# Moving the first input-projection weight loads, their staging buffer and their semaphores from the input-norm phase into the mixers phase

A Trainium2 kernel in raw Bass, reviewed for correctness before it was run.

## The reference

~~~python
import jax, jax.numpy as jnp
from jax import lax
import numpy as np
D_MODEL = 1024
BATCH = 1
SEQ = 1024
DEPTH = 1
D_MIX = D_MODEL
N_MIXERS = 4
GROUP_WIDTH = D_MIX // N_MIXERS
HEAD_DIM = 64
EPS = 1e-6
MASK_VALUE = -1e30
FOX_HEADS = GROUP_WIDTH // HEAD_DIM
FOX_BLOCK = 128
SSD_HEADS = GROUP_WIDTH // HEAD_DIM
SSD_GROUPS = 2
SSD_STATE = 64
SSD_CONV = 4
SSD_CHUNK = 128
SSD_CONV_DIM = GROUP_WIDTH + 2 * SSD_GROUPS * SSD_STATE
GLA_HEADS = 4
GLA_KEY_DIM = GROUP_WIDTH // 2
GLA_HEAD_K = GLA_KEY_DIM // GLA_HEADS
GLA_HEAD_V = GROUP_WIDTH // GLA_HEADS
GLA_GATE_RANK = 16
GLA_TAU = 16.0
GLA_CHUNK = 64
HGRN_HEADS = 4
HGRN_EXPAND = 64
HGRN_FDIM = HGRN_HEADS * HGRN_EXPAND
HGRN_HEAD_V = GROUP_WIDTH // HGRN_HEADS
HGRN_CHUNK = 16
N_MEM = 256
XA_HEADS = 4
XA_HEAD_DIM = D_MODEL // XA_HEADS
D_FF = 256 * ((8 * D_MODEL // 3 + 255) // 256)
FFN_CONV = 3
IN_SPLITS = (
    GROUP_WIDTH, GROUP_WIDTH, GROUP_WIDTH, FOX_HEADS,
    GROUP_WIDTH, SSD_CONV_DIM, SSD_HEADS,
    GLA_KEY_DIM, GLA_KEY_DIM, GROUP_WIDTH, GLA_GATE_RANK, GROUP_WIDTH,
    HGRN_FDIM, HGRN_FDIM, GROUP_WIDTH, GROUP_WIDTH,
)
D_IN = sum(IN_SPLITS)
kernel_name = 'hybrid_fox_ssd_gla_hgrn2_block'
def rms_norm(x, w):
    xf = x.astype(jnp.float32)
    y = xf * lax.rsqrt(jnp.mean(xf * xf, axis=-1, keepdims=True) + EPS)
    return (y * w.astype(jnp.float32)).astype(x.dtype)
def split_columns(t, sizes):
    cuts = np.cumsum(np.asarray(sizes))[:-1].tolist()
    return jnp.split(t, cuts, axis=-1)
def causal_depthwise_conv(x, w, bias):
    k_width, c = w.shape
    y = lax.conv_general_dilated(
        x, w[:, None, :].astype(x.dtype), window_strides=(1,), padding=((k_width - 1, 0),),
        dimension_numbers=('NWC', 'WIO', 'NWC'), feature_group_count=c)
    return y + bias.astype(y.dtype)
def scan_chunk_states(d_state, decay):
    def step(s, inp):
        ds, g = inp
        return s * g + ds, s
    s0 = jnp.zeros_like(d_state[:, 0])
    _, s_in = lax.scan(step, s0, (jnp.moveaxis(d_state, 1, 0), jnp.moveaxis(decay, 1, 0)))
    return jnp.moveaxis(s_in, 0, 1)
def chunked_gated_linear_attention(q, k, v, log_decay, chunk):
    b, t, h, dk = q.shape
    dv = v.shape[-1]
    n = t // chunk
    f32 = jnp.float32
    q = q.astype(f32).reshape(b, n, chunk, h, dk)
    k = k.astype(f32).reshape(b, n, chunk, h, dk)
    v = v.astype(f32).reshape(b, n, chunk, h, dv)
    g_cs = jnp.cumsum(log_decay.astype(f32).reshape(b, n, chunk, h, dk), axis=2)
    q_dec = q * jnp.exp(g_cs)
    k_inv = k * jnp.exp(-g_cs)
    k_end = k * jnp.exp(g_cs[:, :, -1:] - g_cs)
    causal = jnp.tril(jnp.ones((chunk, chunk), bool))
    att = jnp.where(causal, jnp.einsum('bnihd,bnjhd->bnhij', q_dec, k_inv), 0.0)
    o = jnp.einsum('bnhij,bnjhv->bnihv', att, v)
    d_state = jnp.einsum('bnjhd,bnjhv->bnhdv', k_end, v)
    s_in = scan_chunk_states(d_state, jnp.exp(g_cs[:, :, -1])[..., None])
    o = o + jnp.einsum('bnihd,bnhdv->bnihv', q_dec, s_in)
    return o.reshape(b, t, h, dv)
def forgetting_attention(q, k, v, f_logit, q_norm, k_norm, o_norm):
    b, t, _ = q.shape
    q = rms_norm(q.reshape(b, t, FOX_HEADS, HEAD_DIM), q_norm)
    k = rms_norm(k.reshape(b, t, FOX_HEADS, HEAD_DIM), k_norm)
    v = v.reshape(b, t, FOX_HEADS, HEAD_DIM)
    cum_log_f = jnp.cumsum(jax.nn.log_sigmoid(f_logit.astype(jnp.float32)), axis=1)
    cum_log_f = jnp.transpose(cum_log_f, (0, 2, 1))
    scale = HEAD_DIM ** -0.5
    pos = jnp.arange(t)
    outs = []
    for start in range(0, t, FOX_BLOCK):
        end = start + FOX_BLOCK
        logits = jnp.einsum('bqhd,bkhd->bhqk', q[:, start:end], k[:, :end]).astype(jnp.float32) * scale
        logits = logits + cum_log_f[:, :, start:end, None] - cum_log_f[:, :, None, :end]
        causal = pos[start:end, None] >= pos[None, :end]
        probs = jax.nn.softmax(jnp.where(causal, logits, MASK_VALUE), axis=-1)
        outs.append(jnp.einsum('bhqk,bkhd->bqhd', probs.astype(v.dtype), v[:, :end]))
    o = rms_norm(jnp.concatenate(outs, axis=1), o_norm)
    return o.reshape(b, t, GROUP_WIDTH)
def ssd_chunked_scan(x, dt, a, bm, cm):
    b, t, h, p = x.shape
    n = t // SSD_CHUNK
    rep = h // bm.shape[2]
    cs = (b, n, SSD_CHUNK)
    bh = jnp.repeat(bm.astype(jnp.float32), rep, axis=2).reshape(*cs, h, SSD_STATE)
    ch = jnp.repeat(cm.astype(jnp.float32), rep, axis=2).reshape(*cs, h, SSD_STATE)
    xdt = (x * dt[..., None]).reshape(*cs, h, p)
    a_cs = jnp.cumsum((dt * a).reshape(*cs, h), axis=2)
    causal = jnp.tril(jnp.ones((SSD_CHUNK, SSD_CHUNK), bool))[:, :, None]
    seg = a_cs[:, :, :, None, :] - a_cs[:, :, None, :, :]
    decay = jnp.where(causal, jnp.exp(jnp.where(causal, seg, 0.0)), 0.0)
    scores = jnp.einsum('bnihs,bnjhs->bnijh', ch, bh) * decay
    y = jnp.einsum('bnijh,bnjhp->bnihp', scores, xdt)
    to_end = jnp.exp(a_cs[:, :, -1:, :] - a_cs)
    d_state = jnp.einsum('bnjhs,bnjhp->bnhps', bh * to_end[..., None], xdt)
    s_in = scan_chunk_states(d_state, jnp.exp(a_cs[:, :, -1, :])[..., None, None])
    y = y + jnp.einsum('bnihs,bnhps->bnihp', ch * jnp.exp(a_cs)[..., None], s_in)
    return y.reshape(b, t, h, p)
def mamba2_mixer(z, xbc, dt_raw, conv_w, conv_b, dt_bias, a_log, d_skip, g_norm):
    b, t, _ = z.shape
    f32 = jnp.float32
    xbc = jax.nn.silu(causal_depthwise_conv(xbc, conv_w, conv_b))
    xs, bm, cm = split_columns(xbc, (GROUP_WIDTH, SSD_GROUPS * SSD_STATE, SSD_GROUPS * SSD_STATE))
    xs = xs.reshape(b, t, SSD_HEADS, HEAD_DIM).astype(f32)
    dt = jax.nn.softplus(dt_raw.astype(f32) + dt_bias.astype(f32))
    a = -jnp.exp(a_log.astype(f32))
    y = ssd_chunked_scan(xs, dt, a, bm.reshape(b, t, SSD_GROUPS, SSD_STATE),
                         cm.reshape(b, t, SSD_GROUPS, SSD_STATE))
    y = y + xs * d_skip.astype(f32)[:, None]
    y = y.reshape(b, t, GROUP_WIDTH) * jax.nn.silu(z.astype(f32))
    y = rms_norm(y.reshape(b, t, SSD_GROUPS, GROUP_WIDTH // SSD_GROUPS),
                 g_norm.reshape(SSD_GROUPS, GROUP_WIDTH // SSD_GROUPS))
    return y.reshape(b, t, GROUP_WIDTH).astype(z.dtype)
def gla_mixer(q, k, v, gate_lr, r, w_gate_up, b_gate, o_norm):
    b, t, _ = q.shape
    log_alpha = jax.nn.log_sigmoid((gate_lr @ w_gate_up + b_gate).astype(jnp.float32)) / GLA_TAU
    shp = (b, t, GLA_HEADS, GLA_HEAD_K)
    o = chunked_gated_linear_attention(q.reshape(shp) * GLA_HEAD_K ** -0.5, k.reshape(shp),
                                       v.reshape(b, t, GLA_HEADS, GLA_HEAD_V), log_alpha.reshape(shp), GLA_CHUNK)
    o = rms_norm(o, o_norm).reshape(b, t, GROUP_WIDTH)
    return (o * jax.nn.silu(r.astype(jnp.float32))).astype(q.dtype)
def hgrn2_mixer(q, f_logit, inp, g, lower_bound, o_norm):
    b, t, _ = q.shape
    z = f_logit.astype(jnp.float32)
    lb = lower_bound.astype(jnp.float32)
    log_f = jnp.log(lb + (1.0 - lb) * jax.nn.sigmoid(z))
    one_minus_f = (1.0 - lb) * jax.nn.sigmoid(-z)
    shp = (b, t, HGRN_HEADS, HGRN_EXPAND)
    o = chunked_gated_linear_attention(q.reshape(shp), one_minus_f.reshape(shp),
                                       inp.reshape(b, t, HGRN_HEADS, HGRN_HEAD_V), log_f.reshape(shp), HGRN_CHUNK)
    o = rms_norm(o, o_norm).reshape(b, t, GROUP_WIDTH)
    return (o * jax.nn.silu(g.astype(jnp.float32))).astype(q.dtype)
def memory_cross_attention(h, mem_n, w_q, w_kv, w_o, q_norm, k_norm):
    b, t, _ = h.shape
    m = mem_n.shape[1]
    q = rms_norm((h @ w_q).reshape(b, t, XA_HEADS, XA_HEAD_DIM), q_norm)
    k, v = jnp.split(mem_n @ w_kv, 2, axis=-1)
    k = rms_norm(k.reshape(b, m, XA_HEADS, XA_HEAD_DIM), k_norm)
    v = v.reshape(b, m, XA_HEADS, XA_HEAD_DIM)
    logits = jnp.einsum('bthd,bmhd->bhtm', q, k).astype(jnp.float32) * XA_HEAD_DIM ** -0.5
    probs = jax.nn.softmax(logits, axis=-1).astype(v.dtype)
    o = jnp.einsum('bhtm,bmhd->bthd', probs, v).reshape(b, t, D_MODEL)
    return o @ w_o
def conv_glu_ffn(h, w_up, conv_w, conv_b, w_down):
    gate, val = jnp.split(h @ w_up, 2, axis=-1)
    gate = causal_depthwise_conv(gate, conv_w, conv_b)
    return (jax.nn.silu(gate) * val) @ w_down
def setup_inputs(seed: int = 0) -> dict:
    key = jax.random.key(seed)
    ks = iter(jax.random.split(key, 48))
    f32 = jnp.float32
    L = DEPTH
    def nrm(shape, scale):
        return jax.random.normal(next(ks), shape, f32) * scale
    def gain(shape):
        return 1.0 + nrm(shape, 0.02)
    def unif(shape, lo, hi):
        return jax.random.uniform(next(ks), shape, f32, lo, hi)
    x = nrm((BATCH, SEQ, D_MODEL), 1.0)
    mem = nrm((BATCH, N_MEM, D_MODEL), 1.0)
    ln_mix = gain((L, D_MODEL))
    w_in = nrm((L, D_MODEL, D_IN), D_MODEL ** -0.5)
    w_out = nrm((L, D_MIX, D_MODEL), D_MIX ** -0.5)
    fox_f_bias = unif((L, FOX_HEADS), 1.0, 4.0)
    fox_qn = gain((L, HEAD_DIM))
    fox_kn = gain((L, HEAD_DIM))
    fox_on = gain((L, HEAD_DIM))
    ssd_conv_w = nrm((L, SSD_CONV, SSD_CONV_DIM), SSD_CONV ** -0.5)
    ssd_conv_b = nrm((L, SSD_CONV_DIM), 0.02)
    dt0 = jnp.exp(unif((L, SSD_HEADS), float(np.log(1e-3)), float(np.log(1e-1))))
    ssd_dt_bias = dt0 + jnp.log(-jnp.expm1(-dt0))
    ssd_a_log = jnp.log(unif((L, SSD_HEADS), 1.0, 16.0))
    ssd_d = gain((L, SSD_HEADS))
    ssd_norm = gain((L, GROUP_WIDTH))
    gla_w_g2 = nrm((L, GLA_GATE_RANK, GLA_KEY_DIM), GLA_GATE_RANK ** -0.5)
    gla_b_g2 = nrm((L, GLA_KEY_DIM), 0.02)
    gla_norm = gain((L, GLA_HEAD_V))
    hgrn_lb_logits = nrm((L, HGRN_FDIM), 0.5)
    hgrn_norm = gain((L, HGRN_HEAD_V))
    ln_xattn = gain((L, D_MODEL))
    mem_norm = gain((D_MODEL,))
    xa_wq = nrm((L, D_MODEL, D_MODEL), D_MODEL ** -0.5)
    xa_wkv = nrm((L, D_MODEL, 2 * D_MODEL), D_MODEL ** -0.5)
    xa_wo = nrm((L, D_MODEL, D_MODEL), D_MODEL ** -0.5)
    xa_qn = gain((L, XA_HEAD_DIM))
    xa_kn = gain((L, XA_HEAD_DIM))
    ln_ffn = gain((L, D_MODEL))
    ffn_w_up = nrm((L, D_MODEL, 2 * D_FF), D_MODEL ** -0.5)
    ffn_conv_w = nrm((L, FFN_CONV, D_FF), FFN_CONV ** -0.5)
    ffn_conv_b = nrm((L, D_FF), 0.02)
    ffn_w_down = nrm((L, D_FF, D_MODEL), D_FF ** -0.5)
    return {
        'x': x, 'mem': mem, 'ln_mix': ln_mix, 'w_in': w_in, 'w_out': w_out,
        'fox_f_bias': fox_f_bias, 'fox_qn': fox_qn, 'fox_kn': fox_kn, 'fox_on': fox_on,
        'ssd_conv_w': ssd_conv_w, 'ssd_conv_b': ssd_conv_b, 'ssd_dt_bias': ssd_dt_bias,
        'ssd_a_log': ssd_a_log, 'ssd_d': ssd_d, 'ssd_norm': ssd_norm,
        'gla_w_g2': gla_w_g2, 'gla_b_g2': gla_b_g2, 'gla_norm': gla_norm,
        'hgrn_lb_logits': hgrn_lb_logits, 'hgrn_norm': hgrn_norm,
        'ln_xattn': ln_xattn, 'mem_norm': mem_norm, 'xa_wq': xa_wq, 'xa_wkv': xa_wkv,
        'xa_wo': xa_wo, 'xa_qn': xa_qn, 'xa_kn': xa_kn,
        'ln_ffn': ln_ffn, 'ffn_w_up': ffn_w_up, 'ffn_conv_w': ffn_conv_w,
        'ffn_conv_b': ffn_conv_b, 'ffn_w_down': ffn_w_down,
    }
def reference(x, mem, ln_mix, w_in, w_out, fox_f_bias, fox_qn, fox_kn, fox_on,
              ssd_conv_w, ssd_conv_b, ssd_dt_bias, ssd_a_log, ssd_d, ssd_norm,
              gla_w_g2, gla_b_g2, gla_norm, hgrn_lb_logits, hgrn_norm,
              ln_xattn, mem_norm, xa_wq, xa_wkv, xa_wo, xa_qn, xa_kn,
              ln_ffn, ffn_w_up, ffn_conv_w, ffn_conv_b, ffn_w_down):
    mem_n = rms_norm(mem, mem_norm)
    s = jax.nn.softmax(hgrn_lb_logits.astype(jnp.float32), axis=0)
    lower_bounds = jnp.concatenate([jnp.zeros_like(s[:1]), jnp.cumsum(s[1:], axis=0)], axis=0)
    lower_bounds = jnp.clip(lower_bounds, 0.0, 1.0 - 1e-6)
    for l in range(DEPTH):
        h = rms_norm(x, ln_mix[l])
        (fq, fk, fv, ff, sz, sxbc, sdt, gq, gk, gv, ga, gr, hq, hf, hi, hg) = split_columns(h @ w_in[l], IN_SPLITS)
        y_fox = forgetting_attention(fq, fk, fv, ff + fox_f_bias[l], fox_qn[l], fox_kn[l], fox_on[l])
        y_ssd = mamba2_mixer(sz, sxbc, sdt, ssd_conv_w[l], ssd_conv_b[l], ssd_dt_bias[l],
                             ssd_a_log[l], ssd_d[l], ssd_norm[l])
        y_gla = gla_mixer(gq, gk, gv, ga, gr, gla_w_g2[l], gla_b_g2[l], gla_norm[l])
        y_hgrn = hgrn2_mixer(hq, hf, hi, hg, lower_bounds[l], hgrn_norm[l])
        mixed = jnp.concatenate([y_fox.astype(x.dtype), y_ssd.astype(x.dtype),
                                 y_gla.astype(x.dtype), y_hgrn.astype(x.dtype)], axis=-1)
        x = x + mixed @ w_out[l]
        x = x + memory_cross_attention(rms_norm(x, ln_xattn[l]), mem_n, xa_wq[l], xa_wkv[l],
                                       xa_wo[l], xa_qn[l], xa_kn[l])
        x = x + conv_glu_ffn(rms_norm(x, ln_ffn[l]), ffn_w_up[l], ffn_conv_w[l], ffn_conv_b[l], ffn_w_down[l])
    return x
_drawn_inputs = setup_inputs
def setup_inputs(seed=0):
    import zlib
    import numpy as np
    out = dict(_drawn_inputs(seed))
    spreads = {}
    factors = {'fox_qn': 6.85,
     'fox_kn': 7.451,
     'fox_on': 7.083,
     'ssd_conv_b': 5.288,
     'ssd_d': 8.0,
     'ssd_norm': 6.986,
     'gla_b_g2': 8.0,
     'gla_norm': 8.0,
     'hgrn_norm': 8.0,
     'ln_xattn': 8.0,
     'mem_norm': 8.0,
     'xa_qn': 8.0,
     'xa_kn': 8.0,
     'ln_ffn': 5.084,
     'ffn_conv_b': 6.63}
    for name, (base, spread) in spreads.items():
        noise = np.random.default_rng([zlib.crc32(name.encode()), seed]).standard_normal(out[name].shape)
        drawn = base * np.exp(spread * noise) if base else spread * noise
        out[name] = __import__('jax').numpy.asarray(drawn.astype(out[name].dtype))
    for name, factor in factors.items():
        out[name] = (out[name] * factor).astype(out[name].dtype)
    return out
~~~

## The kernel before

This version passed the check below.

Parts that the change does not touch are left out, as marked.

~~~python
from contextlib import ExitStack
import concourse.bass as bass
from concourse import mybir
F32 = mybir.dt.float32
F32R = mybir.dt.float32r
ACT = mybir.ActivationFunctionType
ALU = mybir.AluOpType
AX = mybir.AxisListType
P = 128
D = 1024
T = 1024
KT = D // P
NT = T // P
NW = 512
EPS = 1e-6
LN_EXP = "natural_log_exp_and_others"
N_MEM = 256
XA_HEADS = 4
XA_DIM = D // XA_HEADS
D_FF = 2816
NF = D_FF // P
class Phase:
    done = None
    def __init__(self, nc, name):
        self.nc, self.name, self.sems = nc, name, []
        self.stack, self.inner, self.sem_stack = ExitStack(), ExitStack(), ExitStack()
    def __enter__(self):
        return self
    def sem(self, s):
        one = self.sem_stack.enter_context(self.nc.semaphore(f"{self.name}_{s}"))
        self.sems.append(one)
        return one
    def sb(self, s, shape, dtype=F32):
        return self.stack.enter_context(self.nc.sbuf_tensor(f"{self.name}_{s}", shape, dtype))
    def ps(self, s, shape):
        return self.stack.enter_context(self.nc.psum_tensor(f"{self.name}_{s}", shape, F32))
    def clear_done(self, pool):
        for one in Phase.done.sems if Phase.done else ():
            pool.sem_clear(one)
    def clears(self, block):
        if Phase.done:
            @block.gpsimd
            def _(pool):
                self.clear_done(pool)
    def __exit__(self, *error):
        self.inner.__exit__(*error)
# ... lines 47 to 51 left out
    def finish(nc):
        with nc.Block() as block:
            Phase.done.clears(block)
        Phase.done.sem_stack.close()
        Phase.done = None
def split_matmuls(pe, out, hi_w, lo_w, hi_x, lo_x, first, last):
    pe.matmul(out, hi_w, hi_x, start=first, stop=False)
    pe.matmul(out, hi_w, lo_x, start=False, stop=False)
    return pe.matmul(out, lo_w, hi_x, start=False, stop=last)
def norm_block(nc, name, cst, XR, HH, HL, LNB, tiles, x_loaded, parameters_loaded, zero_weights, first_weights):
    n = len(tiles)
    with Phase(nc, name) as ph, ExitStack() as ctx:
        sem = ph.sem
        XS = ctx.enter_context(nc.sbuf_tensor(f"{name}_xs", [P, 2, D], F32))
        SQ = ctx.enter_context(nc.sbuf_tensor(f"{name}_sq", [P, D], F32))
        SS = ctx.enter_context(nc.sbuf_tensor(f"{name}_ss", [P, n], F32))
        LG = ctx.enter_context(nc.sbuf_tensor(f"{name}_lg", [P, n], F32))
        RS = ctx.enter_context(nc.sbuf_tensor(f"{name}_rs", [P, n], F32))
        tr_bank = [ctx.enter_context(nc.psum_tensor(f"{name}_tr{i}", [P, 4, P], F32)) for i in range(4)]
        squared, logged, rstd_ready, scaled, transposed, hi_ready, lo_ready = (
            sem(s) for s in ("squared", "logged", "rstd", "scaled", "transposed", "hi", "lo"))
        block = ctx.enter_context(nc.Block())
        @block.gpsimd
        def _(pool):
            zero_weights(pool)
            ph.clear_done(pool)
        @block.sync
        def _(sp):
            first_weights(sp)
            sp.wait_ge(parameters_loaded, 64)
        @block.scalar
        def _(act):
            act.preload_act_table_set(LN_EXP)
            def stats(i):
                act.wait_ge(x_loaded[i], 32 if i == 0 else 16)
                act.activation(SQ[:], XR[:, tiles[i], :], ACT.Square, accum_out=SS[:, i:i + 1]).then_inc(squared, 1)
                act.wait_ge(squared, i + 1)
                act.activation(LG[:, i:i + 1], SS[:, i:i + 1], ACT.Ln, scale=1.0 / D,
                               bias=cst["eps"]).then_inc(logged, 1)
                act.wait_ge(logged, i + 1)
                act.activation(RS[:, i:i + 1], LG[:, i:i + 1], ACT.Exp, scale=-0.5).then_inc(rstd_ready, 1)
            stats(0)
            for i in range(n):
                if i + 1 < n:
                    stats(i + 1)
                for g in range(2):
                    u = 2 * i + g
                    act.wait_ge(transposed, u + 1)
                    act.activation(HH[:, 4 * g:4 * g + 4, i * P:(i + 1) * P], tr_bank[u % 4][:], ACT.Copy)\
                       .then_inc(hi_ready, 1)
        @block.vector
        def _(dve):
            def scale(i):
                if i == 0:
                    dve.wait_ge(x_loaded[0], 32)
                dve.wait_ge(rstd_ready, i + 1)
                if i >= 2:
                    dve.wait_ge(transposed, 2 * (i - 1))
                dve.scalar_tensor_tensor(XS[:, i % 2, :], XR[:, tiles[i], :], RS[:, i:i + 1], LNB,
                                         ALU.mult, ALU.mult).then_inc(scaled, 1)
            scale(0)
            for i in range(n):
                if i + 1 < n:
                    scale(i + 1)
                for g in range(2):
                    u = 2 * i + g
                    dve.wait_ge(hi_ready, u + 1)
                    dve.tensor_tensor(HL[:, 4 * g:4 * g + 4, i * P:(i + 1) * P], tr_bank[u % 4][:],
                                      HH[:, 4 * g:4 * g + 4, i * P:(i + 1) * P], ALU.subtract).then_inc(lo_ready, 1)
        @block.tensor
        def _(pe):
# ... lines 123 to 132 left out
def token_major_product(nc, name, HH, HL, w, n_tok, chunks, evac):
    RAW, PART = 4, 3
    steps = [(c, k) for c in range(chunks) for k in range(KT)]
    with Phase(nc, name) as ph, ExitStack() as ctx:
        sem = ph.sem
        WR = ctx.enter_context(nc.sbuf_tensor(f"{name}_wr", [P, RAW, NW], F32))
        WH = ctx.enter_context(nc.sbuf_tensor(f"{name}_wh", [P, PART, NW], F32R))
        WL = ctx.enter_context(nc.sbuf_tensor(f"{name}_wl", [P, PART, NW], F32R))
        bank = [ctx.enter_context(nc.psum_tensor(f"{name}_acc{i}", [P, NW], F32)) for i in range(8)]
# ... lines 142 to 155 left out
        def _(sp):
            for s, (c, k) in enumerate(steps):
                if s >= RAW:
                    sp.wait_ge(w_lo, s - RAW + 1)
                sp.dma_start(WR[:, s % RAW, :], w[k * P:(k + 1) * P, c * NW:(c + 1) * NW])\
                  .then_inc(w_loaded[s % RAW], 16)
        @block.scalar
        def _(act):
            act.preload_act_table_set(LN_EXP)
            ev["act_start"](act)
            for s in range(len(steps)):
                act.wait_ge(w_loaded[s % RAW], 16 * (s // RAW + 1))
                if s >= PART:
                    wait_step(act, s - PART)
                act.activation(WH[:, s % PART, :], WR[:, s % RAW, :], ACT.Copy).then_inc(w_hi, 1)
                if s == 3:
                    ev["act_early"](act)
# ... lines 173 to 200 left out
def residual_product_norm(nc, name, cst, XR, HH, HL, w, ln, n_norm, XS, LNB, presplit=None, x_dram=None):
    RAW = 4
    with Phase(nc, name) as ph:
        sem = ph.sem
        WR = ph.sb("wr", [P, RAW, NW])
        WH, WL = ph.sb("wh", [P, KT, NW], F32R), ph.sb("wl", [P, KT, NW], F32R)
        SS, LG, RS = ph.sb("ss", [P, NT]), ph.sb("lg", [P, NT]), ph.sb("rs", [P, NT])
# ... lines 208 to 218 left out
        def _(sp):
            sp.dma_start(LNB, ln.partition_broadcast(P)).then_inc(ln_loaded, 16)
            for s in range(2 * KT):
                c, k = divmod(s, KT)
                if s >= RAW:
                    sp.wait_ge(w_lo, s - RAW + 1)
                sp.dma_start(WR[:, s % RAW, :], w[k * P:(k + 1) * P, c * NW:(c + 1) * NW])\
                  .then_inc(w_loaded[s % RAW], 16)
        @block.scalar
        def _(act):
            act.preload_act_table_set(LN_EXP)
            for s in range(2 * KT):
                if presplit is not None and s < KT:
                    act.activation(HH[:, s, :], presplit[:, s, :], ACT.Copy).then_inc(src_hi, 1)
                if s == KT and x_dram is not None:
                    act.wait_ge(src_lo, KT)
                    act.dma_start(XR[:], x_dram.rearrange("(t p) d -> p t d", p=P)).then_inc(x_loaded, 16)
                act.wait_ge(w_loaded[s % RAW], 16 * (s // RAW + 1))
                if s >= KT:
                    act.wait_ge(row_done, s - KT + 1)
                act.activation(WH[:, s % KT, :], WR[:, s % RAW, :], ACT.Copy).then_inc(w_hi, 1)
            def stats(i):
                act.wait_ge(added, NT + i + 1)
                if i >= 2:
                    act.wait_ge(transposed, 2 * (i - 1))
                act.activation(XS[:, i % 2, :], XR[:, i, :], ACT.Square, accum_out=SS[:, i:i + 1]).then_inc(squared, 1)
                act.wait_ge(squared, i + 1)
                act.activation(LG[:, i:i + 1], SS[:, i:i + 1], ACT.Ln, scale=1.0 / D,
                               bias=cst["eps"]).then_inc(logged, 1)
                act.wait_ge(logged, i + 1)
                act.activation(RS[:, i:i + 1], LG[:, i:i + 1], ACT.Exp, scale=-0.5).then_inc(rstd_ready, 1)
# ... lines 250 to 259 left out
        def _(dve):
            def weight_lo(s):
                if presplit is not None and s < KT:
                    dve.wait_ge(src_hi, s + 1)
                    dve.tensor_tensor(HL[:, s, :], presplit[:, s, :], HH[:, s, :], ALU.subtract).then_inc(src_lo, 1)
                dve.wait_ge(w_hi, s + 1)
                dve.tensor_tensor(WL[:, s % KT, :], WR[:, s % RAW, :], WH[:, s % KT, :], ALU.subtract)\
# ... lines 267 to 273 left out
            if x_dram is not None:
                dve.wait_ge(x_loaded, 16)
            add(0, 0)
            weight_lo(2 * KT - 1)
# ... lines 278 to 297 left out
        def _(pe):
            def row(c, k, t):
                tok = slice(t * P, (t + 1) * P)
                return split_matmuls(pe, bank[t][:], HH[:, k, tok], HL[:, k, tok], WH[:, k, :], WL[:, k, :],
# ... lines 302 to 336 left out
def head_norm_evac(nc, name, cst, OUT, n_tok, w_norm, scale, KN, wk_norm):
    HPC = NW // XA_DIM
    def make(ctx, sem, bank, bank_done, evacuated):
        n = n_tok * 2
        sb = lambda s, shape: ctx.enter_context(nc.sbuf_tensor(f"{name}_{s}", shape, F32))
        WB, WS, WK, SQ = (sb(s, [P, XA_DIM]) for s in ("wb", "ws", "wk", "sqv"))
        SS, LG, RS = (sb(s, [P, n, HPC]) for s in ("ss", "lg", "rs"))
        KSS, KLG, KRS = (sb(s, [P, 2, XA_HEADS]) for s in ("kss", "klg", "krs"))
        w_loaded, w_scaled, squared, logged, rstd = (sem(s) for s in ("nw", "nws", "sq", "lg", "rs"))
        k_squared, k_logged, k_rstd, k_normed = (sem(s) for s in ("ksq", "klg", "krs", "kn"))
        def act_start(eng):
            eng.dma_start(WB[:], w_norm.partition_broadcast(P)).then_inc(w_loaded, 16)
            eng.dma_start(WK[:], wk_norm.partition_broadcast(P)).then_inc(w_loaded, 16)
        def act_keys(eng):
            for t in range(2):
                for h in range(XA_HEADS):
                    eng.activation(SQ[:], KN[:, t, h * XA_DIM:(h + 1) * XA_DIM], ACT.Square,
                                   accum_out=KSS[:, t, h:h + 1]).then_inc(k_squared, 1)
                    eng.wait_ge(k_squared, XA_HEADS * t + h + 1)
            eng.activation(KLG[:], KSS[:], ACT.Ln, scale=1.0 / XA_DIM, bias=cst["eps"]).then_inc(k_logged, 1)
            eng.wait_ge(k_logged, 1)
            eng.activation(KRS[:], KLG[:], ACT.Exp, scale=-0.5).then_inc(k_rstd, 1)
        def dve_keys(eng):
            eng.wait_ge(w_loaded, 32)
            eng.tensor_scalar(WS[:], WB[:], scale, None, ALU.mult).then_inc(w_scaled, 1)
            eng.wait_ge(w_scaled, 1)
# ... lines 363 to 367 left out
        def act(eng, c):
            for t in range(n_tok):
# ... lines 370 to 372 left out
                for h in range(HPC):
                    eng.activation(SQ[:], b[:, h * XA_DIM:(h + 1) * XA_DIM], ACT.Square,
                                   accum_out=SS[:, u, h:h + 1]).then_inc(squared, 1)
                    eng.wait_ge(squared, HPC * u + h + 1)
                eng.activation(LG[:, u, :], SS[:, u, :], ACT.Ln, scale=1.0 / XA_DIM, bias=cst["eps"]).then_inc(logged, 1)
                eng.wait_ge(logged, u + 1)
                eng.activation(RS[:, u, :], LG[:, u, :], ACT.Exp, scale=-0.5).then_inc(rstd, 1)
# ... lines 380 to 391 left out
def memory_attention_block(nc, cst, QN, KN, V, OH, OL):
    with Phase(nc, "xa") as ph, ExitStack() as ctx:
        sem = ph.sem
        sb = lambda s, shape: ctx.enter_context(nc.sbuf_tensor(f"xa_{s}", shape, F32))
        KTR = sb("ktr", [P, KT, N_MEM])
        QT = sb("qt", [P, 2, KT, P])
        PR = sb("pr", [P, 2, XA_HEADS, N_MEM])
        PT = sb("pt", [P, 2, 2, XA_HEADS, P])
        NM = sb("nm", [P, NT, XA_HEADS])
        SM = sb("sm", [P, NT, XA_HEADS])
        RI = sb("ri", [P, NT, XA_HEADS])
        ps = lambda s: ctx.enter_context(nc.psum_tensor(f"xa_{s}", [P, 4, P], F32))
# ... lines 404 to 538 left out
def ffn_block(nc, u, cst, XR, HH, HL, HALO, CW, CB, w_up, w_down, ln, out, stored):
    RAW, PART = 4, 3
    HT = T // 2
    NTH = HT // P
    UP = 2 * NF
    ITEMS = UP + 2 * NF
    with Phase(nc, f"ff{u}") as ph, ExitStack() as ctx:
        sem = ph.sem
        WR = ctx.enter_context(nc.sbuf_tensor(f"ff{u}_wr", [P, RAW, KT, P], F32))
        WH = ctx.enter_context(nc.sbuf_tensor(f"ff{u}_wh", [P, PART, KT, P], F32R))
        WL = ctx.enter_context(nc.sbuf_tensor(f"ff{u}_wl", [P, PART, KT, P], F32R))
        AH = ctx.enter_context(nc.sbuf_tensor(f"ff{u}_ah", [P, NF, HT], F32R))
        AX = ctx.enter_context(nc.sbuf_tensor(f"ff{u}_ax", [P, NF - 2 * KT, HT], F32R))
        XS = ctx.enter_context(nc.sbuf_tensor(f"ff{u}_xs", [P, 2, D], F32))
        LNB = ctx.enter_context(nc.sbuf_tensor(f"ff{u}_lnb", [P, D], F32))
        SS, LG, RS = (ctx.enter_context(nc.sbuf_tensor(f"ff{u}_{s}", [P, NTH], F32)) for s in ("ss", "lg", "rs"))
        G = ctx.enter_context(nc.sbuf_tensor(f"ff{u}_g", [P, HT + 2], F32))
        Y = XS[:, 0, :].rearrange("p (a b) -> p a b", b=HT)
        TH, AF = XS[:, 1, 0:HT], XS[:, 1, HT:2 * HT]
        bank = [ctx.enter_context(nc.psum_tensor(f"ff{u}_b{i}", [P, NW], F32)) for i in range(8)]
# ... lines 559 to 577 left out
        def _(sp):
            if u == 0:
                sp.dma_start(LNB[:], ln.partition_broadcast(P)).then_inc(ln_loaded, 16)
            for n in range(ITEMS):
                if n >= RAW:
# ... lines 583 to 586 left out
                else:
                    c, k = divmod(n - UP, NF)
                    src = w_down[k * P:(k + 1) * P, c * NW:(c + 1) * NW].rearrange("p (a b) -> p a b", b=P)
                sp.dma_start(part(WR, RAW, n), src).then_inc(w_loaded[n % RAW], 16)
            for c in range(2):
                for t in range(NTH):
# ... lines 593 to 597 left out
        def hi(act, n):
            if n >= ITEMS:
                return
            act.wait_ge(w_loaded[n % RAW], 16 * (n // RAW + 1))
            if n >= PART:
                act.wait_ge(item_done, n - PART + 1)
            act.activation(part(WH, PART, n), part(WR, RAW, n), ACT.Copy).then_inc(w_hi, 1)
        def lo(dve, n):
            if n >= ITEMS:
                return
            dve.wait_ge(w_hi, n + 1)
            dve.tensor_tensor(part(WL, PART, n), part(WR, RAW, n), part(WH, PART, n), ALU.subtract).then_inc(w_lo, 1)
        @block.scalar
        def _(act):
# ... lines 612 to 753 left out
NEG = -1e30
N_PAR = 7 + 4 + 10 + 4
OFF_FOX, OFF_FF = 0, 768
OFF_SZ, OFF_SX, OFF_DT = 772, 1028, 1540
OFF_GQ, OFF_GV, OFF_GA, OFF_GR = 1544, 1800, 2056, 2072
OFF_HQ = 2328
FOX_ITEMS = [OFF_FOX + P * j for j in range(6)]
SSD_ITEMS = [OFF_SZ + P * j for j in range(2)] + [OFF_SX + P * j for j in range(4)]
GLA_ITEMS = [OFF_GQ + P * j for j in range(4)] + [OFF_GR + P * j for j in range(2)]
HGRN_ITEMS = [OFF_HQ + P * j for j in range(8)]
COLS = [None] + HGRN_ITEMS + FOX_ITEMS + SSD_ITEMS + GLA_ITEMS
N_ITEMS = len(COLS)
H0, F0, S0, G0 = 1, 9, 15, 21
PAD = 4
SW = PAD + T
SMALL, W1, A, B = 0, 1, 2, 8
MX0 = 16
SLOT_OF = [SMALL] + [B + j for j in range(8)] + [MX0 + j for j in range(6)] + [B + j for j in range(6)] + [A + j for j in range(6)]
DT_ROW, GA_ROW = 32, 64
CH_GLA, CH_HGRN = 64, 16
def spread(first, last, counts):
# ... lines 775 to 777 left out
        m += c
    assert m == last
    return out
_HG = spread(2 * F0, 2 * S0, [2, 2, 2, 2] + [1, 1, 1, 1, 0, 0, 0, 0])
HG_PREP, HG_TILE = _HG[:4], _HG[4:]
_FX = spread(2 * S0, 2 * G0, [1] * 6 + [1 if n in (4, 9, 14, 20, 25, 30) else 0 for n in range(33)])
FOX_PRE, FOX_UNIT = _FX[:6], _FX[6:]
_SD = spread(2 * G0, 2 * N_ITEMS, [2, 2, 1, 1] + [1] * 6 + [0] * 2)
SSD_CONV, SSD_CHUNK = _SD[:4], _SD[4:]
MIX_RAW = 2
KV_ITEMS = 4 * KT // 2
MEM_STATS, MEM_TR = NT - 3, NT - 2
def first_projection_weights(nc, w, WR, zeroed, w_loaded):
    def zero(pool):
        pool.memset(WR[:, 0, :, :], 0.0).then_inc(zeroed, 1)
    def load(sp):
        sp.wait_ge(zeroed, 1)
        with nc.allow_non_contiguous_dma(reason="narrow column groups"):
            for row, off, n in ((0, OFF_FF, 4), (DT_ROW, OFF_DT, 4), (GA_ROW, OFF_GA, 16)):
                sp.dma_start(WR[:, 0, :, row:row + n], w[:, off:off + n].rearrange("(k p) c -> p k c", p=P))\
                  .then_inc(w_loaded[0], 16)
            for n in range(1, MIX_RAW):
                sp.dma_start(WR[:, n, :, :], w[:, COLS[n]:COLS[n] + P].rearrange("(k p) c -> p k c", p=P))\
                  .then_inc(w_loaded[n], 16)
    return zero, load
def mixers_block(nc, cst, a, SL, WR, w_loaded, MX, HH, HL):
    RAW, PART = MIX_RAW, 2
    ident, eps, one = cst["ident"], cst["eps"], cst["one"]
    with Phase(nc, "mix") as ph:
        sem, sb = ph.sem, ph.sb
        WH = sb("wh", [P, PART, KT, P], F32R)
        WL = sb("wl", [P, PART, KT, P], F32R)
        R10 = sb("scratch", [P, 2560])
        ST = sb("st", [P, NT, 3, 36])
        NEGQ = sb("negq", [P, P])
        NEGK = sb("negk", [P, P])
        M64 = sb("m64", [P, P])
        M16 = sb("m16", [P, P])
        BM = sb("bm", [P, 4, 64])
        BO64 = sb("bo64", [P, P])
# ... lines 818 to 821 left out
        PB = sb("pb", [P, 3])
        NWT = sb("nwt", [P, 8])
        CWS = sb("cws", [P, 4, 4])
        CBS = sb("cbs", [P, 4])
        DSK = sb("dsk", [P, 2])
        WG2 = sb("wg2", [P, P])
        BG2 = sb("bg2", [P, 1])
        NM = sb("nm", [P, 32])
        SUM = sb("sum", [P, 32])
        RIN = sb("rin", [P, 32])
        BT = sb("bt", [P, P])
        MST = sb("mst", [P, 3, 2])
        S_SSD = sb("s_ssd", [P, 4, 64])
        ED = sb("ed", [P, 2, 64])
        gb = [ph.ps(f"gb{i}", [P, NW]) for i in range(2)]
        M = [ph.ps(f"m{i}", [P, NW]) for i in range(6)]
        M3 = [m[:].rearrange("p (a b) -> p a b", b=P) for m in M]
        data = lambda s: SL[:, s, PAD:SW] if s < MX0 else MX[:, s - MX0, :]
        tile = lambda s, i: data(s)[:, i * P:(i + 1) * P]
        made = {}
        def E(s):
            if s not in made:
                made[s] = sem(s)
            return made[s]
        def own(eng, s):
            count = [0]
            def link(ins):
                count[0] += 1
                ins.then_inc(E(s), 1)
                eng.wait_ge(E(s), count[0])
            return link
        def two_rows(buf, slot):
            return buf[:, slot, :, :].rearrange("p a b -> p (a b)").rearrange("p (k c) -> p k c", k=2)
        half = lambda ap, h: ap[:, h * NW:(h + 1) * NW]
        mx = lambda t: MX[:, t, :]
        VT = SL[:, A:A + 2, :].rearrange("p a b -> p (a b)")[:, 0:2 * T].rearrange("p (t c) -> p t c", c=256)
        SC = [data(A + 2), data(A + 3), data(A + 4)]
        CB = [data(A + 5), data(W1)]
        FQ, FK, FV = MX0, MX0 + 2, MX0 + 4
        PTS = [R10[:, NW * i:NW * (i + 1)] for i in range(3)]
        FOX_UNITS = [(hp, i, hh) for hp in range(2) for i in range(NT) for hh in range(2)]
        PIECES = [(n, c) for n, (hp, i, hh) in enumerate(FOX_UNITS) for c in range((i * P + P + NW - 1) // NW)]
        GROUPS = [(n, g) for n, (hp, i, hh) in enumerate(FOX_UNITS) for g in range(i // 4 + 1)]
        piece_of, group_of = {u: m for m, u in enumerate(PIECES)}, {u: m for m, u in enumerate(GROUPS)}
        scr = MX[:, 4:6, :].rearrange("p a b -> p (a b)")
        D_, SCD, EA = scr[:, 0:512], [scr[:, 512:1024], scr[:, 1024:1536]], scr[:, 1536:2048]
        CA, XDT, XDTE = data(W1)[:, 0:512], data(W1)[:, 512:768], data(W1)[:, 768:1024]
        CMC = [R10[:, 256 * i:256 * i + 256].rearrange("p (g t) -> p g t", g=2) for i in range(2)]
        QX = R10[:, 0:512].rearrange("p (h t) -> p h t", h=4)
        ATT = [R10[:, 512 + 512 * i:1024 + 512 * i].rearrange("p (h t) -> p h t", h=4) for i in range(2)]
        VK = [R10[:, 1536 + 512 * i:2048 + 512 * i].rearrange("p (a c) -> p a c", c=P) for i in range(2)]
        MEM_LN, MEM_SQ = R10[:, 512:1536], R10[:, 1536:2560]
        S_GLA = S_SSD[:].rearrange("p a b -> p (a b)")
        work = SL[:, W1:W1 + 5, :].rearrange("p a b -> p (a b)")
        VX = work[:, 0:2048].rearrange("p (h c d) -> p h c d", h=4, c=8)
        S_HG = work[:, 2048:2048 + 2304].rearrange("p (q c e) -> p q c e", q=2, c=9)
        UNITS = []
        def units(places, w, ones, sq, rs):
            for t, col in zip(places, w):
                UNITS.extend((half(data(t), h), col, ones, half(data(sq), h), half(data(rs), h)) for h in range(2))
        units((MX0 + 6, MX0 + 7), (6, 6), BO64, A + 4, A + 5)
        units((FQ, FQ + 1, FK, FK + 1), (0, 0, 1, 1), BO64, A + 2, A + 3)
        units((MX0, MX0 + 1), (2, 2), BO64, B + 6, B + 7)
        units((MX0 + 2, MX0 + 3), (3, 4), BO128, B + 6, B + 7)
        units((MX0 + 4, MX0 + 5), (5, 5), BO64, B + 6, B + 7)
        block = ph.inner.enter_context(nc.Block())
        @block.sync
        def _(sp):
            w = a["w_in"][0]
            sp.wait_ge(E("zeroed"), 1)
            with nc.allow_non_contiguous_dma(reason="narrow column groups and parameter columns"):
                col = lambda v: v.rearrange("(p o) -> p o", o=1)
                par = [(PB[0:4, 1:2], col(a["fox_f_bias"][0])), (PB[DT_ROW:DT_ROW + 4, 1:2], col(a["ssd_dt_bias"][0])),
                       (PB[DT_ROW:DT_ROW + 4, 2:3], col(a["ssd_a_log"][0])),
                       (WG2[GA_ROW:GA_ROW + 16, :], a["gla_w_g2"][0]), (BG2[:], col(a["gla_b_g2"][0])),
                       (CBS[:], a["ssd_conv_b"][0].rearrange("(t p) -> p t", p=P)),
                       (NWT[:, 3:5], a["ssd_norm"][0].rearrange("(t p) -> p t", p=P))]
                par += [(CWS[:, :, j], a["ssd_conv_w"][0, j].rearrange("(t p) -> p t", p=P)) for j in range(4)]
                for b in range(2):
                    par += [(NWT[64 * b:64 * b + 64, c:c + 1], col(a[k][0])) for c, k in
                            ((0, "fox_qn"), (1, "fox_kn"), (2, "fox_on"), (5, "gla_norm"), (6, "hgrn_norm"))]
# ... lines 903 to 908 left out
            for n in range(RAW, N_ITEMS):
                sp.wait_ge(E("g_lo"), n - RAW + 1)
                sp.dma_start(WR[:, n % RAW, :, :], w[:, COLS[n]:COLS[n] + P].rearrange("(k p) c -> p k c", p=P))\
                  .then_inc(w_loaded[n % RAW], 16)
            for j in range(KV_ITEMS):
                n, (c, kk) = N_ITEMS + j, divmod(j, KT // 2)
                if j == 0:
                    sp.wait_ge(E("conv_out"), 4)
                    for t in range(2):
                        sp.dma_start(data(B + 6 + t), a["mem"][0, t * P:(t + 1) * P, :]).then_inc(E("mem_loaded"), 16)
                    sp.dma_start(MEM_LN, a["mem_norm"].partition_broadcast(P)).then_inc(E("mem_loaded"), 16)
                sp.wait_ge(E("g_lo"), n - RAW + 1)
                sp.dma_start(two_rows(WR, n % RAW), a["xa_wkv"][0][2 * kk * P:2 * (kk + 1) * P, c * NW:(c + 1) * NW]
                             .rearrange("(k p) c -> p k c", p=P)).then_inc(w_loaded[n % RAW], 16)
        @block.gpsimd
        def _(pool):
            link = own(pool, "pool_own")
            link(pool.memset(PB[:], 1.0))
            link(pool.memset(PB[:, 1:2], 0.0))
            link(pool.memset(PB[DT_ROW:64, 0:1], -1.0))
            pool.memset(WG2[:], 0.0).then_inc(E("zeroed"), 1)
            ph.clear_done(pool)
            pool.memset(SL[:, :, 0:PAD], 0.0).then_inc(E("pads"), 1)
            pool.wait_ge(E("pads"), 1)
            pool.wait_ge(E("zeroed"), 1)
            link(pool.memset(MX[0:64, 5, :], 1.0))
            pool.memset(MX[DT_ROW:64, 5, 0:T:P], 0.0).then_inc(E("restart"), 1)
            pool.wait_ge(E("restart"), 1)
            for m, v in ((NEGQ, 0.0), (NEGK, 0.0), (M64, 1.0), (M16, 1.0), (BM, 1.0), (BO64, 1.0 / 64), (HM4, 1.0),
# ... lines 938 to 954 left out
            for m, n in ((HM4, 4), (HM2, 2), (CM8, 8)):
                w = P // n
                keep(m[:], ALU.is_ge, 0, [[-w, n]], 1)
                keep(m[:], ALU.is_ge, w - 1, [[w, n]], -1)
            pool.memset(S_SSD[:], 0.0).then_inc(E("masks"), 1)
            pool.memset(R10[:, 512:1536], 0.0).then_inc(E("att_zero"), 1)
            pool.wait_ge(E("h_prep"), 2)
# ... lines 962 to 994 left out
        def _(act):
            link = own(act, "act_own")
            act.preload_act_table_set(LN_EXP)
            def hi(n):
                if n >= N_ITEMS + KV_ITEMS:
                    return
                act.wait_ge(w_loaded[n % RAW], 16 * (n // RAW + (3 if n % RAW == 0 else 1)))
                if n >= PART:
                    act.wait_ge(E("g_mm"), 2 * (n - PART) + 2)
                act.activation(WH[:, n % PART, :, :], WR[:, n % RAW, :, :], ACT.Copy).then_inc(E("g_hi"), 1)
            next_out = [0]
            def copy_out(upto):
# ... lines 1007 to 1013 left out
            def halves(m0, m1):
                for m in range(m0, m1):
                    copy_out(m)
                    if m % 2 == 0:
                        hi(m // 2 + 1)
            def items(n0, n1):
                halves(2 * n0, 2 * n1)
                copy_out(2 * n1)
# ... lines 1022 to 1063 left out
            act.wait_ge(E("params"), 16 * N_PAR)
            act.activation(PB[DT_ROW:DT_ROW + 4, 2:3], PB[DT_ROW:DT_ROW + 4, 2:3], ACT.Exp).then_inc(E("sm_a"), 1)
            act.wait_ge(E("sm_abs"), 1)
            link(act.activation(MX[0:64, 6, :], MX[0:64, 4, :], ACT.Exp, scale=-1.0))
            act.activation(MX[0:64, 6, :], MX[0:64, 6, :], ACT.Ln, bias=one[0:64, :]).then_inc(E("sm_ln"), 1)
            act.wait_ge(E("sm_te"), 1)
            act.activation(MX[0:64, 4, :], MX[0:64, 4, :], ACT.Exp).then_inc(E("sm_we"), 1)
            for i in range(NT):
                act.wait_ge(E("st_tr"), i + 1)
# ... lines 1073 to 1134 left out
            def fox_out(n):
# ... lines 1136 to 1144 left out
                r = slice(64 * hh, 64 * hh + 64)
                act.activation(MX[r, hp, i * P:(i + 1) * P], M[5][r, 0:P], ACT.Copy).then_inc(E("av_ev"), 1)
            for n in range(len(FOX_UNITS) + 1):
                if n % 16 == 0 and n < 32:
# ... lines 1149 to 1244 left out
        def _(dve):
            link = own(dve, "dve_own")
            def halves(m0, m1):
                for m in range(m0, m1):
                    if m % 2 == 0:
                        lo(m // 2 + 1)
            def items(n0, n1):
                halves(2 * n0, 2 * n1)
            def lo(n):
# ... lines 1254 to 1396 left out
            S = S_SSD
            for c in range(NT):
# ... lines 1399 to 1446 left out
                if c >= MEM_TR:
                    t = c - MEM_TR
                    for g in range(2):
                        dve.wait_ge(E("mem_hi"), 2 * t + g + 1)
                        dve.tensor_tensor(HL[:, 4 * g:4 * g + 4, t * P:(t + 1) * P],
                                          gb[g][:].rearrange("p (a b) -> p a b", b=P),
                                          HH[:, 4 * g:4 * g + 4, t * P:(t + 1) * P], ALU.subtract).then_inc(E("mem_lo"), 1)
            kv(0, 1)
            gate(2, data(B), data(B + 6), mx(2))
# ... lines 1456 to 1489 left out
            S = lambda n: z[:, 256 * (n % 4):256 * (n % 4) + 256]
            DM = lambda n: u[:, 256 * (n % 2):256 * (n % 2) + 256]
# ... lines 1492 to 1516 left out
        def _(pe):
            def halves(m0, m1):
                for m in range(m0, m1):
# ... lines 1520 to 1527 left out
                    mm.then_inc(E("g_mm"), 1)
            def items(n0, n1):
                halves(2 * n0, 2 * n1)
            def kv(j0, j1):
# ... lines 1532 to 1543 left out
            def norms(u0, u1):
                for u in range(u0, u1):
# ... lines 1546 to 1549 left out
                    pe.matmul(M[4 + u % 2][:], ones[:], sq, start=True, stop=True).then_inc(E("n_ms"), 1)
            def row(r):
                return ident[:, r:r + 1].to_broadcast([P, P])
            items(0, 1)
# ... lines 1554 to 1793 left out
            kv(14, KV_ITEMS)
def constants_block(nc, cst_tiles, a, CW, CB, loaded, XR, LNB, x, x_loaded):
    ident, ones, eps = cst_tiles
    with Phase(nc, "const") as ph, ExitStack() as ctx:
# ... lines 1798 to 1801 left out
        def _(pool):
            pool.memset(ident[:], 0.0).then_inc(zeroed, 1)
            pool.wait_ge(zeroed, 1)
            pool.affine_select(out=ident[:], in_=ident[:], compare_op=ALU.not_equal, fill=1.0, base=0,
                               pattern=[[-1, P]], channel_multiplier=1).then_inc(filled, 1)
# ... lines 1807 to 1809 left out
        def _(sp):
            for i in range(NT):
                sp.dma_start(XR[:, i, :], x[i * P:(i + 1) * P, :]).then_inc(x_loaded[i], 16)
                if i == 0:
                    sp.dma_start(LNB, a["ln_mix"][0].partition_broadcast(P)).then_inc(x_loaded[0], 16)
            with nc.allow_non_contiguous_dma(reason="small parameter columns"):
                for j in range(3):
                    sp.dma_start(CW[:, :, j], a["ffn_conv_w"][0, j].rearrange("(f p) -> p f", p=P)).then_inc(loaded, 16)
                sp.dma_start(CB[:], a["ffn_conv_b"][0].rearrange("(f p) -> p f", p=P)).then_inc(loaded, 16)
def build(nc, a, out):
    x, mem = a["x"][0], a["mem"][0]
    with ExitStack() as ctx:
        sb = lambda c, s, shape, dt=F32: c.enter_context(nc.sbuf_tensor(s, shape, dt))
        ident, ones, eps = sb(ctx, "ident", [P, P]), sb(ctx, "ones1", [P, 1]), sb(ctx, "eps", [P, 1])
        CW, CB = sb(ctx, "CW", [P, NF, 3]), sb(ctx, "CB", [P, NF])
        HALO = sb(ctx, "HALO", [P, NF, 2])
        stored = ctx.enter_context(nc.semaphore("stored"))
        cst = {"ident": ident[:], "eps": eps[:], "one": ones[:]}
        XR = sb(ctx, "XR", [P, NT, D])
        x_loaded = [ctx.enter_context(nc.semaphore(f"x_loaded{i}")) for i in range(NT)]
        loaded = ctx.enter_context(nc.semaphore("ffn_parameters_loaded"))
        HH, HL = sb(ctx, "HH", [P, KT, T], F32R), sb(ctx, "HL", [P, KT, T], F32R)
        with ExitStack() as attn:
            SL = sb(attn, "slots", [P, 16, SW])
            LNB = SL[:, 0, 0:D]
            constants_block(nc, (ident, ones, eps), a, CW, CB, loaded, XR, LNB, x, x_loaded)
            with ExitStack() as mix:
                WR = sb(mix, "mix_wr", [P, MIX_RAW, KT, P])
                w_loaded = [ctx.enter_context(nc.semaphore(f"mix_w_loaded{i}")) for i in range(MIX_RAW)]
                zeroed = ctx.enter_context(nc.semaphore("mix_w_zeroed"))
                norm_block(nc, "n1", cst, XR, HH, HL, LNB, range(NT), x_loaded, loaded,
                           *first_projection_weights(nc, a["w_in"][0], WR, zeroed, w_loaded))
                mixers_block(nc, cst, a, SL, WR, w_loaded, XR, HH, HL)
            QN, KN, V, XS, LNB = (SL[:, s:s + n, PAD:SW] for s, n in ((0, NT), (B, 2), (B + 2, 2), (B + 4, 2), (B + 6, 1)))
            residual_product_norm(nc, "wo", cst, XR, HH, HL, a["w_out"][0], a["ln_xattn"][0], NT, XS, LNB[:, 0, :],
                                  XR, x)
            token_major_product(nc, "q", HH, HL, a["xa_wq"][0], NT, 2,
                                head_norm_evac(nc, "qn", cst, QN, NT, a["xa_qn"][0], XA_DIM ** -0.5, KN, a["xa_kn"][0]))
            memory_attention_block(nc, cst, QN, KN, V, HH, HL)
            residual_product_norm(nc, "xo", cst, XR, HH, HL, a["xa_wo"][0], a["ln_ffn"][0], NT // 2, XS, LNB[:, 0, :])
        for u in range(2):
            ffn_block(nc, u, cst, XR, HH, HL, HALO, CW, CB, a["ffn_w_up"][0], a["ffn_w_down"][0],
                      a["ln_ffn"][0], out, stored)
        Phase.finish(nc)
def kernel(**inputs):
    import numpy as _np
    import concourse.bacc as _bacc
    from concourse import mybir as _mybir
    from concourse.bass_utils import run_bass_kernel_spmd as _run
    nc = _bacc.Bacc("TRN2", target_bir_lowering=False, num_devices=1)
    arrays, args = {}, {}
    for name, value in inputs.items():
        arrays[f"in_{name}"] = _np.ascontiguousarray(value)
        args[name] = nc.dram_tensor(f"in_{name}", arrays[f"in_{name}"].shape, _mybir.dt.float32,
                                    kind="ExternalInput").ap()
    out = nc.dram_tensor("out", (1, T, D), _mybir.dt.float32, kind="ExternalOutput").ap()
    build(nc, args, out[0])
    return _run(nc, [arrays], core_ids=[0]).results[0]["out"]
~~~

## The change

The mixers phase takes ownership of its whole weight pipeline. It allocates the raw staging ring `WR` and the `w_loaded` semaphores itself, zeroes the packed narrow-column slot on GpSimd, and issues the first loads from its own sync stream. The norm phase goes back to normalising only, with the shared `ph.clears(block)` helper clearing the previous phase's semaphores. The extra buffer scope, the separate zero semaphore and an alias for the GLA state are dropped.

~~~diff
--- before.py
+++ after.py
@@ -57,9 +57,9 @@
 def split_matmuls(pe, out, hi_w, lo_w, hi_x, lo_x, first, last):
     pe.matmul(out, hi_w, hi_x, start=first, stop=False)
     pe.matmul(out, hi_w, lo_x, start=False, stop=False)
     return pe.matmul(out, lo_w, hi_x, start=False, stop=last)
-def norm_block(nc, name, cst, XR, HH, HL, LNB, tiles, x_loaded, parameters_loaded, zero_weights, first_weights):
+def norm_block(nc, name, cst, XR, HH, HL, LNB, tiles, x_loaded, parameters_loaded):
     n = len(tiles)
     with Phase(nc, name) as ph, ExitStack() as ctx:
         sem = ph.sem
         XS = ctx.enter_context(nc.sbuf_tensor(f"{name}_xs", [P, 2, D], F32))
@@ -70,15 +70,11 @@
         tr_bank = [ctx.enter_context(nc.psum_tensor(f"{name}_tr{i}", [P, 4, P], F32)) for i in range(4)]
         squared, logged, rstd_ready, scaled, transposed, hi_ready, lo_ready = (
             sem(s) for s in ("squared", "logged", "rstd", "scaled", "transposed", "hi", "lo"))
         block = ctx.enter_context(nc.Block())
-        @block.gpsimd
-        def _(pool):
-            zero_weights(pool)
-            ph.clear_done(pool)
+        ph.clears(block)
         @block.sync
         def _(sp):
-            first_weights(sp)
             sp.wait_ge(parameters_loaded, 64)
         @block.scalar
         def _(act):
             act.preload_act_table_set(LN_EXP)
@@ -783,29 +779,16 @@
 _FX = spread(2 * S0, 2 * G0, [1] * 6 + [1 if n in (4, 9, 14, 20, 25, 30) else 0 for n in range(33)])
 FOX_PRE, FOX_UNIT = _FX[:6], _FX[6:]
 _SD = spread(2 * G0, 2 * N_ITEMS, [2, 2, 1, 1] + [1] * 6 + [0] * 2)
 SSD_CONV, SSD_CHUNK = _SD[:4], _SD[4:]
-MIX_RAW = 2
 KV_ITEMS = 4 * KT // 2
 MEM_STATS, MEM_TR = NT - 3, NT - 2
-def first_projection_weights(nc, w, WR, zeroed, w_loaded):
-    def zero(pool):
-        pool.memset(WR[:, 0, :, :], 0.0).then_inc(zeroed, 1)
-    def load(sp):
-        sp.wait_ge(zeroed, 1)
-        with nc.allow_non_contiguous_dma(reason="narrow column groups"):
-            for row, off, n in ((0, OFF_FF, 4), (DT_ROW, OFF_DT, 4), (GA_ROW, OFF_GA, 16)):
-                sp.dma_start(WR[:, 0, :, row:row + n], w[:, off:off + n].rearrange("(k p) c -> p k c", p=P))\
-                  .then_inc(w_loaded[0], 16)
-            for n in range(1, MIX_RAW):
-                sp.dma_start(WR[:, n, :, :], w[:, COLS[n]:COLS[n] + P].rearrange("(k p) c -> p k c", p=P))\
-                  .then_inc(w_loaded[n], 16)
-    return zero, load
-def mixers_block(nc, cst, a, SL, WR, w_loaded, MX, HH, HL):
-    RAW, PART = MIX_RAW, 2
+def mixers_block(nc, cst, a, SL, MX, HH, HL):
+    RAW, PART = 2, 2
     ident, eps, one = cst["ident"], cst["eps"], cst["one"]
     with Phase(nc, "mix") as ph:
         sem, sb = ph.sem, ph.sb
+        WR = sb("wr", [P, RAW, KT, P])
         WH = sb("wh", [P, PART, KT, P], F32R)
         WL = sb("wl", [P, PART, KT, P], F32R)
         R10 = sb("scratch", [P, 2560])
         ST = sb("st", [P, NT, 3, 36])
@@ -837,8 +820,9 @@
         M = [ph.ps(f"m{i}", [P, NW]) for i in range(6)]
         M3 = [m[:].rearrange("p (a b) -> p a b", b=P) for m in M]
         data = lambda s: SL[:, s, PAD:SW] if s < MX0 else MX[:, s - MX0, :]
         tile = lambda s, i: data(s)[:, i * P:(i + 1) * P]
+        w_loaded = [sem(f"w_loaded{i}") for i in range(RAW)]
         made = {}
         def E(s):
             if s not in made:
                 made[s] = sem(s)
@@ -870,9 +854,8 @@
         QX = R10[:, 0:512].rearrange("p (h t) -> p h t", h=4)
         ATT = [R10[:, 512 + 512 * i:1024 + 512 * i].rearrange("p (h t) -> p h t", h=4) for i in range(2)]
         VK = [R10[:, 1536 + 512 * i:2048 + 512 * i].rearrange("p (a c) -> p a c", c=P) for i in range(2)]
         MEM_LN, MEM_SQ = R10[:, 512:1536], R10[:, 1536:2560]
-        S_GLA = S_SSD[:].rearrange("p a b -> p (a b)")
         work = SL[:, W1:W1 + 5, :].rearrange("p a b -> p (a b)")
         VX = work[:, 0:2048].rearrange("p (h c d) -> p h c d", h=4, c=8)
         S_HG = work[:, 2048:2048 + 2304].rearrange("p (q c e) -> p q c e", q=2, c=9)
         UNITS = []
@@ -887,10 +870,17 @@
         block = ph.inner.enter_context(nc.Block())
         @block.sync
         def _(sp):
             w = a["w_in"][0]
+            narrow = ((0, OFF_FF, 4), (DT_ROW, OFF_DT, 4), (GA_ROW, OFF_GA, 16))
             sp.wait_ge(E("zeroed"), 1)
             with nc.allow_non_contiguous_dma(reason="narrow column groups and parameter columns"):
+                for row, off, n in narrow:
+                    sp.dma_start(WR[:, 0, :, row:row + n], w[:, off:off + n].rearrange("(k p) c -> p k c", p=P))\
+                      .then_inc(w_loaded[0], 16)
+                for n in range(1, RAW):
+                    sp.dma_start(WR[:, n, :, :], w[:, COLS[n]:COLS[n] + P].rearrange("(k p) c -> p k c", p=P))\
+                      .then_inc(w_loaded[n], 16)
                 col = lambda v: v.rearrange("(p o) -> p o", o=1)
                 par = [(PB[0:4, 1:2], col(a["fox_f_bias"][0])), (PB[DT_ROW:DT_ROW + 4, 1:2], col(a["ssd_dt_bias"][0])),
                        (PB[DT_ROW:DT_ROW + 4, 2:3], col(a["ssd_a_log"][0])),
                        (WG2[GA_ROW:GA_ROW + 16, :], a["gla_w_g2"][0]), (BG2[:], col(a["gla_b_g2"][0])),
@@ -922,8 +912,9 @@
                              .rearrange("(k p) c -> p k c", p=P)).then_inc(w_loaded[n % RAW], 16)
         @block.gpsimd
         def _(pool):
             link = own(pool, "pool_own")
+            link(pool.memset(WR[:, 0, :, :], 0.0))
             link(pool.memset(PB[:], 1.0))
             link(pool.memset(PB[:, 1:2], 0.0))
             link(pool.memset(PB[DT_ROW:64, 0:1], -1.0))
             pool.memset(WG2[:], 0.0).then_inc(E("zeroed"), 1)
@@ -1832,16 +1823,11 @@
         with ExitStack() as attn:
             SL = sb(attn, "slots", [P, 16, SW])
             LNB = SL[:, 0, 0:D]
             constants_block(nc, (ident, ones, eps), a, CW, CB, loaded, XR, LNB, x, x_loaded)
-            with ExitStack() as mix:
-                WR = sb(mix, "mix_wr", [P, MIX_RAW, KT, P])
-                w_loaded = [ctx.enter_context(nc.semaphore(f"mix_w_loaded{i}")) for i in range(MIX_RAW)]
-                zeroed = ctx.enter_context(nc.semaphore("mix_w_zeroed"))
-                norm_block(nc, "n1", cst, XR, HH, HL, LNB, range(NT), x_loaded, loaded,
-                           *first_projection_weights(nc, a["w_in"][0], WR, zeroed, w_loaded))
-                mixers_block(nc, cst, a, SL, WR, w_loaded, XR, HH, HL)
+            norm_block(nc, "n1", cst, XR, HH, HL, LNB, range(NT), x_loaded, loaded)
             QN, KN, V, XS, LNB = (SL[:, s:s + n, PAD:SW] for s, n in ((0, NT), (B, 2), (B + 2, 2), (B + 4, 2), (B + 6, 1)))
+            mixers_block(nc, cst, a, SL, XR, HH, HL)
             residual_product_norm(nc, "wo", cst, XR, HH, HL, a["w_out"][0], a["ln_xattn"][0], NT, XS, LNB[:, 0, :],
                                   XR, x)
             token_major_product(nc, "q", HH, HL, a["xa_wq"][0], NT, 2,
                                 head_norm_evac(nc, "qn", cst, QN, NT, a["xa_qn"][0], XA_DIM ** -0.5, KN, a["xa_kn"][0]))
~~~

## The check

The check is the build for the chip, then a run in the instruction-level simulator with its race detector on. The run must end, and the outputs must be finite and agree with the reference within bounds. The ways it can end:

A. it passes
B. a data race: two accesses to the same memory (SBUF, PSUM or DRAM) that nothing orders, a PSUM bank conflict among them
C. a semaphore race: a wait that different increments can meet, or an increment or clear that is not ordered with a wait and can change what the wait sees
D. deadlock or hang: instructions wait on each other for ever, whether the build finds the cycle, the simulator stops, or the run times out
E. NaN or inf turns up in an output or on the way
F. wrong values: finite, but they differ from the reference by more than the check allows
G. a read of memory that was never written or still holds another tile's data, or an access out of bounds
H. the build refuses the kernel: no space, an operand or instruction that the hardware rules do not allow, or a check of the builder such as low-precision accumulation
I. the chip stops the program with an error

## The review, before the run

**Zeroing against the narrow loads.** Slot 0 of `WR` is now cleared by `link(pool.memset(WR[:, 0, :, :], 0.0))`. `link` makes the pool wait for its own completion count before going on. Three linked `PB` memsets follow, then `pool.memset(WG2[:], 0.0).then_inc(E("zeroed"), 1)`. SP runs `sp.wait_ge(E("zeroed"), 1)` before the three narrow DMAs. So "zeroed" at 1 implies the `WR` memset has finished, although the increment sits on a different instruction. With `link` the order holds.

The three DMAs write columns 0–3, 32–35 and 64–79, which are disjoint. The rest of slot 0 is zero, so the full-slot read in `hi(0)` meets no unwritten bytes. Slot 1 is written whole by its own DMA, and the memset does not touch it.

**Counts on `w_loaded`.** Slot 0 receives 3 × 16 = 48 for item 0, then 16 for each even item. `hi(n)` waits for `16 * (n // RAW + 3)`: 48 at n=0 and 64 at n=2. Slot 1 waits for 16 at n=1 and 32 at n=3. These match the before version. The next load of a slot is issued only after `sp.wait_ge(E("g_lo"), n - RAW + 1)`, so increments for different uses of one slot do not mix.

**Clearing.** `w_loaded` now belongs to the phase and is cleared by GpSimd in the "wo" phase. There are 27 + 16 = 43 items. `kv(14, KV_ITEMS)` on PE needs the last of them, so ACT has waited for every DMA increment before the mixers block ends. The clear follows the same block boundary as every other `E(...)` semaphore.

**Deadlock.** The new chain is pool memsets, SP loads, ACT `hi(0)`. The pool waits only on itself before "zeroed", and SP waits only on "zeroed" before these loads. No cycle arises.

**Norm phase.** `ph.clears(block)` gives GpSimd the same `clear_done` call as before. `Phase.done` is the constants phase, so the branch is taken. SP still waits for `parameters_loaded` at 64, which matches four DMAs of 16. `x_loaded`, `LNB` and the PSUM banks are untouched.

**SBUF space.** `WR` is 2 × 8 × 128 × 4 B = 8 KiB per partition. It used to be allocated just before the mixers buffers and is now the first of them, so the mixers footprint is unchanged. The norm phase uses 8 KiB less. `WR` now reuses space freed by the norm phase's `XS`, but only after that phase's block has ended. Other mixers buffers such as `WH` already relied on that boundary.

**Semaphores.** Three long-lived ones go and two phase ones arrive, so the live count falls by one. The name `mix_w_loaded{i}` is still unique.

**Reuse of `WR`.** SP refills slot 0 with item 2 only after `g_lo` reaches 1. That comes after DVE's `lo(0)`, which itself follows ACT's `hi(0)`.

**Names and arguments.** The call `mixers_block(nc, cst, a, SL, XR, HH, HL)` matches the new signature. The `QN, KN, V, XS, LNB` views are only built earlier, after `norm_block` has used the old `LNB`; no instruction is emitted by that line. `MIX_RAW` and `first_projection_weights` have no remaining visible use.

**Least trusted place.** The deletion of `S_GLA = S_SSD[:].rearrange(...)`. If an omitted line still names `S_GLA`, tracing stops with a `NameError`. No shown line uses it. The late DVE section, after the SSD gate, keeps its state in `S = lambda n: z[:, 256 * (n % 4):...]`, and the SSD loop uses `S = S_SSD`. That suggests the alias was already dead.

**Numerics.** The same weights reach the same arithmetic in the same order; only the time of the first loads changes. The cost is that these loads no longer overlap the norm phase.

Chances: A 0.91, B 0.02, C 0.015, D 0.01, E 0.003, F 0.007, G 0.01, H 0.02, I 0.005.

Forecast: A

## The result

The version passed the check.

## Which parts matter

Each of these was run through the same check:

- the change without its part at lines 891 to 893 (from `sp.wait_ge(E("zeroed"), 1)`) of the kernel before: deadlocked ("DeadlockException: Deadlock detected! / simulate(): machine quiescent with 69 timeline(s) still parked — deadlock: /   core 0 I-15681: parked on DeviceAcquire { device: Engine { engine: Pool, component: WAIT_STAGE }, role: OTHER, parts: DeviceParts { mask: 65535, mode: 0 } }")

## Why

**What the run with a part left out shows.** The part at lines 891 to 893 puts the first loads of `WR` into the mixers' sync stream. Without it the simulator reports "Deadlock detected!" with 69 timelines parked. Those loads are therefore needed.

In code order, the scalar stream's `hi(0)` waits for `16 * (0 + 3)` = 48 on `w_loaded[0]`. The sync stream, with the part gone, reaches slot 0 first at n=2 of `for n in range(RAW, N_ITEMS)`. Before that DMA stands `sp.wait_ge(E("g_lo"), n - RAW + 1)`, a wait for 1.

By its name and its counts, `g_lo` comes from the vector engine's low part of item 0, which needs `g_hi` from `hi(0)`. So ACT waits for a load from SP, while SP waits for a step that follows ACT. This chain is read from the code, and the body of `lo` is among the lines left out. The message itself names only one parked Pool instruction, so it confirms the stop but not the chain.

**Zero before load.** The zeroing of slot 0 is `link(pool.memset(WR[:, 0, :, :], 0.0))`. `link` increments `pool_own` and then makes Pool wait for its own count. The increment of `zeroed` sits on a later instruction, the `WG2` memset, yet it can come only after the `WR` memset has completed. SP waits on `zeroed` before the three narrow DMAs.

Dropping the memset would have left columns 4–31, 36–63 and 80–127 without a write by this phase, and `hi(0)` reads them. That was not run.

**Counts.** There are 27 + 16 = 43 items. Slot 0 takes 3 loads for item 0 and 21 more for items 2 to 42: 48 + 336 = 384. The last wait, at n=42, is `16 * (21 + 3)` = 384. Slot 1 takes 21 loads, 336 in all, and the wait at n=41 is `16 * (20 + 1)` = 336.

Three DMAs share `w_loaded[0]`, but the wait asks for their full sum, so their order does not matter. A wait for 16 there could pass with two groups still in flight. Not run.

**Slot reuse.** Item 2 goes into slot 0 only after `g_lo` reaches 1, and every later item follows the same rule. The moved loads are the first RAW items, which need no such wait.

**Ownership.** `w_loaded` is now made with `sem`, so it joins `ph.sems`, which a later phase clears through `clear_done`. The last increments are consumed inside the mixers block, before that clear. The norm phase keeps its own clear through `ph.clears(block)`, which makes the same `clear_done` call as the code it replaced.

**Space and names.** `WR` takes 2 × 8 × 128 × 4 B = 8 KiB per partition, as before. The build accepted the layout, and dropping `S_GLA` raised no error.

**Not settled.** No run isolates the memset, its `link`, the norm-phase clear or the removal of the alias. Their explanations rest on the code and on the passing run of the whole.

## On a chip

Nothing shown ran on a chip, and the pass says nothing of speed: from the code, the first weight loads no longer overlap the norm phase. The Trainium skill's GPSIMD Engine Reference says consecutive Pool instructions do not hold the Q7 cores together, and the wait inside `link` makes the `WR` memset complete before the `WG2` memset that raises `zeroed` starts, so the order does not rest on how the cores run.

## The review in hindsight

The forecast was right. The deciding step was to see that `zeroed` is incremented on the `WG2` memset and not on the `WR` memset, and that it still covers the `WR` memset: `zeroed` at 1 "implies the `WR` memset has finished". The slot counts were also worked with numbers and hold to the last item.

The review called `S_GLA` the least trusted place, since a use in a left-out line would stop tracing. The pass closes that doubt.

The deadlock paragraph is right that the new chain has no cycle, but it does not say that the steady-state loop cannot start itself. `range(RAW, N_ITEMS)` waits on `g_lo` before its first load, so the moved loads are what lets that ring start. The run with the part left out shows how much depends on them.

"`WR` now reuses space freed by the norm phase's `XS`" is an inference about addresses that no printed line states. The conclusion does not depend on it, because the phase boundary orders the two either way.

## What to carry to other kernels

When a ring's first loads move from one phase to another, check that they still exist exactly once: a refill loop that waits on its own consumer cannot start without them, and leaving them out here ended in a deadlock. If one increment stands for several earlier writes, find what makes each of them complete first. Where several DMAs share a semaphore, wait for their full sum, and check that no later DMA can add to it before that wait is met; the Trainium skill's page on DMA bandwidth and descriptors says an intermediate value does not tell which bytes have landed.
